# Width of the first-layer matmuls for the prompt units in the KV-compression stage

A Trainium2 kernel in raw Bass, reviewed for correctness before it was run.

## The reference

~~~python
import math
import jax, jax.numpy as jnp
from jax import lax
import numpy as np
D_MODEL = 1024
BATCH = 1
SEQ = 512
DEPTH = 2
DEC_BATCH = 8
DEC_SEQ = 1
PAST_LEN = 1024
PAGE_SIZE = 128
N_MIXERS = 2
N_NSA_LAYERS = (DEPTH + 1) // 2
N_SSM_LAYERS = DEPTH // 2
N_HEADS = 16
HEAD_DIM = 64
N_KV_HEADS = 4
GROUP = N_HEADS // N_KV_HEADS
CMP_BLOCK = 32
CMP_STRIDE = 16
CMP_RATIO = CMP_BLOCK // CMP_STRIDE
SEL_BLOCK = 64
TOP_N = 16
WINDOW = 512
Q_CHUNK = 64
ROPE_THETA = 10000.0
Q_W = N_HEADS * HEAD_DIM
KV_W = N_KV_HEADS * HEAD_DIM
IN_W = Q_W + 6 * KV_W + 3 * N_HEADS
SSM_GROUP = 16
SSM_GROUPS = D_MODEL // SSM_GROUP
SSM_STATE = 64
D_FF = 4 * D_MODEL
EPS = 1e-6
NEG = -1e30
FORCE = 1e9
kernel_name = 'nsa_s5_hybrid_decoder_step'
def rms_norm(x, g):
    xf = x.astype(jnp.float32)
    y = xf * lax.rsqrt(jnp.mean(xf * xf, axis=-1, keepdims=True) + EPS)
    return (y * g.astype(jnp.float32)).astype(x.dtype)
def rope(x, pos):
    half = HEAD_DIM // 2
    inv = ROPE_THETA ** (-jnp.arange(half, dtype=jnp.float32) / half)
    ang = pos.astype(jnp.float32)[:, None] * inv[None, :]
    cos = jnp.cos(ang)[None, :, None, :]
    sin = jnp.sin(ang)[None, :, None, :]
    xf = x.astype(jnp.float32)
    x1, x2 = xf[..., :half], xf[..., half:]
    return jnp.concatenate([x1 * cos - x2 * sin, x2 * cos + x1 * sin], axis=-1).astype(x.dtype)
def masked_softmax(s, mask):
    s = jnp.where(mask, s.astype(jnp.float32), NEG)
    m = jnp.max(s, axis=-1, keepdims=True)
    e = jnp.where(mask, jnp.exp(s - m), 0.0)
    return e / jnp.maximum(jnp.sum(e, axis=-1, keepdims=True), 1e-20)
def compress(raw, w1, w2, pe):
    b, l = raw.shape[0], raw.shape[1]
    n_sb = l // CMP_STRIDE
    nc = n_sb - CMP_RATIO + 1
    sb = raw[:, :n_sb * CMP_STRIDE].reshape(b, n_sb, CMP_STRIDE, N_KV_HEADS, HEAD_DIM)
    w1r = w1.reshape(CMP_RATIO, CMP_STRIDE, HEAD_DIM, HEAD_DIM)
    per = pe.reshape(CMP_RATIO, CMP_STRIDE, HEAD_DIM)
    parts = []
    for r in range(CMP_RATIO):
        pr = jnp.einsum('bnskd,sde->bnke', sb + per[r][None, None, :, None, :], w1r[r])
        parts.append(pr[:, r:r + nc])
    h = sum(parts[1:], parts[0])
    return jnp.einsum('bnke,ef->bnkf', jax.nn.gelu(h), w2)
def nsa_attend(q, q_rot, gates, q_pos, kc, vc, kblk, vblk, kw, vw, kw_pos):
    b, tq = q.shape[0], q.shape[1]
    scale = HEAD_DIM ** -0.5
    qg = q.reshape(b, tq, N_KV_HEADS, GROUP, HEAD_DIM)
    qrg = q_rot.reshape(b, tq, N_KV_HEADS, GROUP, HEAD_DIM)
    nc = kc.shape[1]
    c_start = jnp.arange(nc, dtype=jnp.int32) * CMP_STRIDE
    mask_c = (c_start + CMP_BLOCK - 1)[None, :] <= q_pos[:, None]
    s_c = jnp.einsum('bqkgd,bckd->bkgqc', qg, kc) * scale
    p_c = masked_softmax(s_c, mask_c)
    o_c = jnp.einsum('bkgqc,bckd->bqkgd', p_c.astype(vc.dtype), vc)
    nsel = kblk.shape[1]
    blk = jnp.arange(nsel, dtype=jnp.int32)
    s_start = blk * SEL_BLOCK
    overlap = ((c_start[:, None] < s_start[None, :] + SEL_BLOCK)
               & (c_start[:, None] + CMP_BLOCK > s_start[None, :])).astype(jnp.float32)
    imp = jnp.einsum('bkgqc,cs->bkqs', p_c, overlap)
    cur = q_pos // SEL_BLOCK
    forced = (blk[None, :] == 0) | (blk[None, :] == cur[:, None]) | (blk[None, :] == cur[:, None] - 1)
    causal = s_start[None, :] <= q_pos[:, None]
    imp = jnp.where(forced, FORCE, jnp.where(causal, imp, NEG))
    n_top = min(TOP_N, nsel)
    _, top = lax.top_k(imp, n_top)
    gather = jax.vmap(jax.vmap(lambda blocks, idx: blocks[idx]))
    k_sel = gather(jnp.moveaxis(kblk, 3, 1), top)
    v_sel = gather(jnp.moveaxis(vblk, 3, 1), top)
    k_pos = top[..., None] * SEL_BLOCK + jnp.arange(SEL_BLOCK, dtype=jnp.int32)
    mask_s = (k_pos <= q_pos[None, None, :, None, None]).reshape(b, N_KV_HEADS, 1, tq, n_top * SEL_BLOCK)
    s_s = jnp.einsum('bqkgd,bkqnpd->bkgqnp', qrg, k_sel) * scale
    p_s = masked_softmax(s_s.reshape(b, N_KV_HEADS, GROUP, tq, n_top * SEL_BLOCK), mask_s)
    o_s = jnp.einsum('bkgqm,bkqmd->bqkgd', p_s.astype(vblk.dtype),
                     v_sel.reshape(b, N_KV_HEADS, tq, n_top * SEL_BLOCK, HEAD_DIM))
    dist = q_pos[:, None] - kw_pos[None, :]
    mask_w = (dist >= 0) & (dist <= WINDOW) & (kw_pos[None, :] >= 0)
    s_w = jnp.einsum('bqkgd,blkd->bkgql', qrg, kw) * scale
    p_w = masked_softmax(s_w, mask_w)
    o_w = jnp.einsum('bkgql,blkd->bqkgd', p_w.astype(vw.dtype), vw)
    gk = gates.reshape(b, tq, N_KV_HEADS, GROUP, 3)[..., None]
    o = gk[..., 0, :] * o_c + gk[..., 1, :] * o_s + gk[..., 2, :] * o_w
    return o.reshape(b, tq, N_HEADS, HEAD_DIM)
def nsa_project(xn, w_in, pos):
    b, t = xn.shape[0], xn.shape[1]
    proj = jnp.einsum('btd,de->bte', xn, w_in)
    q = proj[..., :Q_W].reshape(b, t, N_HEADS, HEAD_DIM)
    kv = proj[..., Q_W:Q_W + 6 * KV_W].reshape(b, t, 6, N_KV_HEADS, HEAD_DIM)
    gates = jax.nn.sigmoid(proj[..., Q_W + 6 * KV_W:].astype(jnp.float32)).astype(xn.dtype)
    gates = gates.reshape(b, t, N_HEADS, 3)
    return (q, rope(q, pos), gates, kv[:, :, 0], kv[:, :, 1], rope(kv[:, :, 2], pos), kv[:, :, 3],
            rope(kv[:, :, 4], pos), kv[:, :, 5])
def nsa_prompt(xn, w_in, w_o, cmp_w1, cmp_w2, cmp_pe):
    b, t = xn.shape[0], xn.shape[1]
    pos = jnp.arange(t, dtype=jnp.int32)
    q, q_rot, gates, k_c, v_c, k_s, v_s, k_w, v_w = nsa_project(xn, w_in, pos)
    kc = compress(k_c, cmp_w1[0], cmp_w2[0], cmp_pe[0])
    vc = compress(v_c, cmp_w1[1], cmp_w2[1], cmp_pe[1])
    nsel = t // SEL_BLOCK
    kblk = k_s.reshape(b, nsel, SEL_BLOCK, N_KV_HEADS, HEAD_DIM)
    vblk = v_s.reshape(b, nsel, SEL_BLOCK, N_KV_HEADS, HEAD_DIM)
    pad = ((0, 0), (WINDOW, 0), (0, 0), (0, 0))
    kwp = jnp.pad(k_w, pad)
    vwp = jnp.pad(v_w, pad)
    n_chunks = t // Q_CHUNK
    def to_chunks(a):
        return jnp.moveaxis(a.reshape((b, n_chunks, Q_CHUNK) + a.shape[2:]), 1, 0)
    starts = jnp.arange(n_chunks, dtype=jnp.int32) * Q_CHUNK
    def chunk_fn(args):
        qc, qrc, gc, start = args
        q_pos = start + jnp.arange(Q_CHUNK, dtype=jnp.int32)
        kw = lax.dynamic_slice_in_dim(kwp, start, Q_CHUNK + WINDOW, axis=1)
        vw = lax.dynamic_slice_in_dim(vwp, start, Q_CHUNK + WINDOW, axis=1)
        kw_pos = start - WINDOW + jnp.arange(Q_CHUNK + WINDOW, dtype=jnp.int32)
        return nsa_attend(qc, qrc, gc, q_pos, kc, vc, kblk, vblk, kw, vw, kw_pos)
    o = lax.map(chunk_fn, (to_chunks(q), to_chunks(q_rot), to_chunks(gates), starts))
    o = jnp.moveaxis(o, 0, 1).reshape(b, t, Q_W)
    y = jnp.einsum('bte,ed->btd', o, w_o)
    kv_cmp = jnp.stack([k_c, v_c], axis=2)
    kv_sel = jnp.stack([k_s, v_s], axis=2)
    kv_win = jnp.stack([kwp[:, -WINDOW:], vwp[:, -WINDOW:]], axis=2)
    return y, kv_cmp, kv_sel, kv_win
def nsa_sample(xn, kv_cmp_pages, kv_sel_pages, kv_win_buf, page_table, w_in, w_o, cmp_w1, cmp_w2, cmp_pe):
    b, t = xn.shape[0], xn.shape[1]
    past = page_table.shape[1] * PAGE_SIZE
    pos = past + jnp.arange(t, dtype=jnp.int32)
    q, q_rot, gates, k_c, v_c, k_s, v_s, k_w, v_w = nsa_project(xn, w_in, pos)
    def gather_past(pages):
        return pages[page_table].reshape(b, past, 2, N_KV_HEADS, HEAD_DIM)
    cmp_new = jnp.stack([k_c, v_c], axis=2)
    cmp_all = jnp.concatenate([gather_past(kv_cmp_pages), cmp_new], axis=1)
    kc = compress(cmp_all[:, :, 0], cmp_w1[0], cmp_w2[0], cmp_pe[0])
    vc = compress(cmp_all[:, :, 1], cmp_w1[1], cmp_w2[1], cmp_pe[1])
    sel_new = jnp.stack([k_s, v_s], axis=2)
    sel_all = jnp.concatenate([gather_past(kv_sel_pages), sel_new], axis=1)
    l = past + t
    nsel = -(-l // SEL_BLOCK)
    sel_all = jnp.pad(sel_all, ((0, 0), (0, nsel * SEL_BLOCK - l), (0, 0), (0, 0), (0, 0)))
    sel_blk = sel_all.reshape(b, nsel, SEL_BLOCK, 2, N_KV_HEADS, HEAD_DIM)
    win_all = jnp.concatenate([kv_win_buf, jnp.stack([k_w, v_w], axis=2)], axis=1)
    kw_pos = past - WINDOW + jnp.arange(WINDOW + t, dtype=jnp.int32)
    o = nsa_attend(q, q_rot, gates, pos, kc, vc, sel_blk[:, :, :, 0], sel_blk[:, :, :, 1],
                   win_all[:, :, 0], win_all[:, :, 1], kw_pos)
    y = jnp.einsum('bte,ed->btd', o.reshape(b, t, Q_W), w_o)
    return y, cmp_new, sel_new, win_all[:, -WINDOW:]
def s5_mix(xn, h0, a_re, a_im, log_dt, b_re, b_im, c_re, c_im, d_skip, w_glu, b_glu):
    b, t = xn.shape[0], xn.shape[1]
    f32 = jnp.float32
    u = xn.astype(f32).reshape(b, t, SSM_GROUPS, SSM_GROUP)
    a = lax.complex(a_re.astype(f32), a_im.astype(f32))
    dt = jnp.exp(log_dt.astype(f32))[:, None]
    a_bar = jnp.exp(a * dt)
    b_bar = ((a_bar - 1.0) / a)[:, :, None] * lax.complex(b_re.astype(f32), b_im.astype(f32))
    c = lax.complex(c_re.astype(f32), c_im.astype(f32))
    bu = jnp.einsum('gnc,btgc->btgn', b_bar, u.astype(jnp.complex64))
    h_init = lax.complex(h0[:, 0].astype(f32), h0[:, 1].astype(f32))
    bu = bu.at[:, 0].add(a_bar[None] * h_init)
    a_seq = jnp.broadcast_to(a_bar, (1, t) + a_bar.shape)
    def combine(left, right):
        a_l, b_l = left
        a_r, b_r = right
        return a_r * a_l, a_r * b_l + b_r
    _, h = lax.associative_scan(combine, (a_seq, bu), axis=1)
    y = jnp.real(jnp.einsum('gcn,btgn->btgc', c, h)) + d_skip.astype(f32).reshape(SSM_GROUPS, SSM_GROUP) * u
    y = jax.nn.gelu(y.reshape(b, t, D_MODEL))
    out = y * jax.nn.sigmoid(y @ w_glu.astype(f32) + b_glu.astype(f32))
    h_last = h[:, -1]
    state = jnp.stack([jnp.real(h_last), jnp.imag(h_last)], axis=1)
    return out.astype(xn.dtype), state
def sq_relu_mlp(x, w1, w2):
    h = jax.nn.relu(x @ w1)
    return (h * h) @ w2
def setup_inputs(seed: int = 0) -> dict:
    key = jax.random.key(seed)
    ks = jax.random.split(key, 32)
    f32 = jnp.float32
    n_pages = PAST_LEN // PAGE_SIZE
    n_used = DEC_BATCH * n_pages
    n_pool = (5 * n_used + 3) // 4
    def nrm(k, shape, s):
        return jax.random.normal(k, shape, f32) * s
    kv_page_shape = (N_NSA_LAYERS, n_pool, PAGE_SIZE, 2, N_KV_HEADS, HEAD_DIM)
    ssm_shape = (N_SSM_LAYERS, SSM_GROUPS, SSM_STATE)
    return {
        'x_prompt': nrm(ks[0], (BATCH, SEQ, D_MODEL), 1.0),
        'x_sample': nrm(ks[1], (DEC_BATCH, DEC_SEQ, D_MODEL), 1.0),
        'cache_kv_cmp': nrm(ks[2], kv_page_shape, 1.0),
        'cache_kv_sel': nrm(ks[3], kv_page_shape, 1.0),
        'cache_kv_win': nrm(ks[4], (N_NSA_LAYERS, DEC_BATCH, WINDOW, 2, N_KV_HEADS, HEAD_DIM), 1.0),
        'state_ssm': nrm(ks[5], (N_SSM_LAYERS, DEC_BATCH, 2, SSM_GROUPS, SSM_STATE), 0.1),
        'page_table': jax.random.permutation(ks[6], n_pool)[:n_used].reshape(DEC_BATCH, n_pages).astype(jnp.int32),
        'norm_g': 1.0 + nrm(ks[7], (DEPTH, 4, D_MODEL), 0.02),
        'mlp_w1': nrm(ks[8], (DEPTH, D_MODEL, D_FF), D_MODEL ** -0.5),
        'mlp_w2': nrm(ks[9], (DEPTH, D_FF, D_MODEL), D_FF ** -0.5),
        'nsa_w_in': nrm(ks[10], (N_NSA_LAYERS, D_MODEL, IN_W), D_MODEL ** -0.5),
        'nsa_w_o': nrm(ks[11], (N_NSA_LAYERS, Q_W, D_MODEL), Q_W ** -0.5),
        'nsa_cmp_w1': nrm(ks[12], (N_NSA_LAYERS, 2, CMP_BLOCK * HEAD_DIM, HEAD_DIM), (CMP_BLOCK * HEAD_DIM) ** -0.5),
        'nsa_cmp_w2': nrm(ks[13], (N_NSA_LAYERS, 2, HEAD_DIM, HEAD_DIM), HEAD_DIM ** -0.5),
        'nsa_cmp_pe': nrm(ks[14], (N_NSA_LAYERS, 2, CMP_BLOCK, HEAD_DIM), 0.1),
        's5_a_re': -0.5 + nrm(ks[15], ssm_shape, 0.01),
        's5_a_im': math.pi * jnp.arange(SSM_STATE, dtype=f32) + nrm(ks[16], ssm_shape, 0.01),
        's5_log_dt': jax.random.uniform(ks[17], (N_SSM_LAYERS, SSM_GROUPS), f32, math.log(1e-3), math.log(1e-1)),
        's5_b_re': nrm(ks[18], (N_SSM_LAYERS, SSM_GROUPS, SSM_STATE, SSM_GROUP), (2 * SSM_GROUP) ** -0.5),
        's5_b_im': nrm(ks[19], (N_SSM_LAYERS, SSM_GROUPS, SSM_STATE, SSM_GROUP), (2 * SSM_GROUP) ** -0.5),
        's5_c_re': nrm(ks[20], (N_SSM_LAYERS, SSM_GROUPS, SSM_GROUP, SSM_STATE), 0.5),
        's5_c_im': nrm(ks[21], (N_SSM_LAYERS, SSM_GROUPS, SSM_GROUP, SSM_STATE), 0.5),
        's5_d': nrm(ks[22], (N_SSM_LAYERS, D_MODEL), 1.0),
        's5_w_glu': nrm(ks[23], (N_SSM_LAYERS, D_MODEL, D_MODEL), D_MODEL ** -0.5),
        's5_b_glu': nrm(ks[24], (N_SSM_LAYERS, D_MODEL), 0.01),
    }
def reference(x_prompt, x_sample, cache_kv_cmp, cache_kv_sel, cache_kv_win, state_ssm, page_table,
              norm_g, mlp_w1, mlp_w2, nsa_w_in, nsa_w_o, nsa_cmp_w1, nsa_cmp_w2, nsa_cmp_pe,
              s5_a_re, s5_a_im, s5_log_dt, s5_b_re, s5_b_im, s5_c_re, s5_c_im, s5_d, s5_w_glu, s5_b_glu):
    hp, hs = x_prompt, x_sample
    cmp_p, cmp_s, sel_p, sel_s, win_p, win_s, ssm_p, ssm_s = [], [], [], [], [], [], [], []
    for i in range(DEPTH):
        li = i // N_MIXERS
        g = norm_g[i]
        xp, xs = rms_norm(hp, g[0]), rms_norm(hs, g[0])
        if i % N_MIXERS == 0:
            yp, kc_p, ks_p, kw_p = nsa_prompt(xp, nsa_w_in[li], nsa_w_o[li], nsa_cmp_w1[li], nsa_cmp_w2[li], nsa_cmp_pe[li])
            ys, kc_s, ks_s, kw_s = nsa_sample(xs, cache_kv_cmp[li], cache_kv_sel[li], cache_kv_win[li], page_table,
                                              nsa_w_in[li], nsa_w_o[li], nsa_cmp_w1[li], nsa_cmp_w2[li], nsa_cmp_pe[li])
            cmp_p.append(kc_p)
            cmp_s.append(kc_s)
            sel_p.append(ks_p)
            sel_s.append(ks_s)
            win_p.append(kw_p)
            win_s.append(kw_s)
        else:
            h0p = jnp.zeros((hp.shape[0], 2, SSM_GROUPS, SSM_STATE), jnp.float32)
            yp, st_p = s5_mix(xp, h0p, s5_a_re[li], s5_a_im[li], s5_log_dt[li], s5_b_re[li], s5_b_im[li],
                              s5_c_re[li], s5_c_im[li], s5_d[li], s5_w_glu[li], s5_b_glu[li])
            ys, st_s = s5_mix(xs, state_ssm[li], s5_a_re[li], s5_a_im[li], s5_log_dt[li], s5_b_re[li], s5_b_im[li],
                              s5_c_re[li], s5_c_im[li], s5_d[li], s5_w_glu[li], s5_b_glu[li])
            ssm_p.append(st_p)
            ssm_s.append(st_s)
        hp = hp + rms_norm(yp, g[1])
        hs = hs + rms_norm(ys, g[1])
        hp = hp + rms_norm(sq_relu_mlp(rms_norm(hp, g[2]), mlp_w1[i], mlp_w2[i]), g[3])
        hs = hs + rms_norm(sq_relu_mlp(rms_norm(hs, g[2]), mlp_w1[i], mlp_w2[i]), g[3])
    return (hp, hs, jnp.stack(cmp_p), jnp.stack(cmp_s), jnp.stack(sel_p), jnp.stack(sel_s),
            jnp.stack(win_p), jnp.stack(win_s), jnp.stack(ssm_p), jnp.stack(ssm_s))
_drawn_inputs = setup_inputs
def setup_inputs(seed=0):
    import zlib
    import numpy as np
    out = dict(_drawn_inputs(seed))
    spreads = {}
    factors = {'s5_a_re': 11.87, 's5_b_glu': 26.266}
    for name, (base, spread) in spreads.items():
        noise = np.random.default_rng([zlib.crc32(name.encode()), seed]).standard_normal(out[name].shape)
        drawn = base * np.exp(spread * noise) if base else spread * noise
        out[name] = __import__('jax').numpy.asarray(drawn.astype(out[name].dtype))
    for name, factor in factors.items():
        out[name] = (out[name] * factor).astype(out[name].dtype)
    return out
~~~

## The kernel before

This version passed the check below.

Parts that the change does not touch are left out, as marked.

~~~python
from contextlib import ExitStack, contextmanager
import numpy as np
import concourse.bass as bass
from concourse import mybir
F32 = mybir.dt.float32
I32 = mybir.dt.int32
ACT = mybir.ActivationFunctionType
ALU = mybir.AluOpType
AX = mybir.AxisListType
P = 128
D = 1024
SEQ = 512
NB = 8
T = SEQ + NB
HALF = T // 2
KD = D // P
QT = SEQ // P
DFF = 4 * D
KF = DFF // P
NH, HD, NKV, GRP = 16, 64, 4, 4
KVW = NKV * HD
ROW = 2 * KVW
PAST, PAGE = 1024, 128
NPAGE = PAST // PAGE
POOL_PAGES = (5 * NB * NPAGE + 3) // 4
WIN = 512
STRIDE = 16
NSUB = PAST // STRIDE
NCS = NSUB - 1
NSUBP = SEQ // STRIDE
NCP = NSUBP - 1
SELB = 64
NSEL = PAST // SELB + 1
SCALE = HD ** -0.5
EPS = 1e-6
BIG = 1e30
G, CH, NS = 64, 16, 64
GP = G // 2
L = 8
NCH = SEQ // L
def constants():
# ... lines 42 to 50 left out
    cos_t = np.tile(cos.T, (4, 1))
    sin_t = np.tile(np.concatenate([-sin.T, sin.T]), (2, 1))
# ... lines 53 to 71 left out
class Core:
    def __init__(self, nc, ctx, dram):
        self.nc, self.ctx, self.dram, self.sems = nc, ctx, dram, []
        self.psum = ctx.enter_context(nc.psum_tensor("psum", [P, 8, 512], F32))
    def buf(self, name, shape, dt=F32, ctx=None):
        return (ctx or self.ctx).enter_context(self.nc.sbuf_tensor(name, shape, dt))
    def place(self, name, shape, offset, dt=F32):
        return self.nc.alloc_sbuf_tensor_at(name, shape, dt, offset=self.base + offset)
    def sem(self, name):
        self.sems.append(self.nc.alloc_semaphore(name=name))
# ... lines 82 to 93 left out
CK = 8
NG = 512
MF = D // P
# ... lines 97 to 99 left out
PASSES = 3
KC = CK // 2
def stage_out_mlp(c, layer, w_mix, x, y, places, first, tables):
    nc, ps = c.nc, c.psum
    A_FILLS = 2 * MF
    GROUPS_U = DFF // NG
    PAIRS = 2 * (GROUPS_U - 1)
    MOVED = PAIRS - 3
    NCHUNK = KF // CK
    STEPS = PASSES * NCHUNK
    LAST = MF - 2
    TABLE_AT = {0: 0, 1: 1, 2: 2, 4: 3, 5: 4, 6: 5, 8: 6, 9: 7}
# ... lines 112 to 155 left out
    LAST_BANKS = {(0, 0): 0, (0, 1): 1, (1, 0): 2, (1, 1): 6}
    SUM_BANKS = {"mix": (0, 4), "down": (7, 4)}
    H_BANKS = (5, 0)
# ... lines 159 to 177 left out
    with nc.Block() as block:
# ... lines 179 to 221 left out
        def _(pe):
# ... lines 223 to 329 left out
            UP_USE = {1: 6, 3: 7, 2: 2, 4: 2, 6: 2, 7: 2}
# ... lines 331 to 703 left out
def stage_glu_mlp(c, layer, w_mix, x, y, places, first, bias):
    nc, ps = c.nc, c.psum
    A_FILLS = 2 * MF
    GROUPS_U = DFF // NG
    PAIRS = 2 * (GROUPS_U - 1)
    NCHUNK = KF // CK
    STEPS = PASSES * NCHUNK
    LAST = MF - 2
# ... lines 712 to 749 left out
    LAST_BANKS = {(0, 0): 0, (0, 1): 1, (1, 0): 2, (1, 1): 6}
    SUM_BANKS = {"mix": (0, 4), "down": (7, 4)}
    Y_BANKS = [(3, 5), (0, 1), (3, 5), (0, 1), (7, 2)]
# ... lines 753 to 1250 left out
def stage_project(c):
# ... lines 1252 to 1254 left out
    HN = NG // 2
# ... lines 1256 to 1280 left out
    with ExitStack() as mine:
# ... lines 1282 to 1293 left out
        ORDER_KV = (1, 2, 0)
        def bank_of(n):
            return (n + 4) % 6
        KH, TH = KD // 2, SEQ // 2
        TILES_KV = (2, 3, 4, 0, 1)
        JOINS = ((0, 1, 2, 5), (1, 1, 3, 1), (2, 1, 4, 2), (3, 2, 5, 3), (1, 1, 5, 3), (2, 2, 6, 4), (1, 1, 7, 5))
# ... lines 1300 to 1562 left out
                    nc.vector.tensor_sub(w_s3[:, 1], w_part(i, 1, 1), w_s3[:, 0]).then_inc(w_summed, 1)
                    nc.vector.tensor_sub(w_s3[:, 2], w_part(i, 1, 1), w_part(i, 0, 1)).then_inc(w_summed, 1)
                    dve.wait_ge(w_summed, 4 * i + 2)
                    nc.vector.tensor_sub(w_s4, w_s3[:, 1], w_part(i, 1, 0)).then_inc(w_summed, 1)
                def join_kv(i, b):
                    corners = kv_part(b, 0, 0), kv_part(b, 0, 1), kv_part(b, 1, 0), kv_part(b, 1, 1)
                    dve.wait_ge(first_copied, i + 1)
                    for n, (out, old, product, bank) in enumerate(JOINS):
                        if n == 6 and i < 2:
                            sum_w(i + 1)
                        if n == 6 and b == 0:
                            dve.wait_ge(gates_kept, QT + 1)
                            for rows, ts in ((slice(0, P), slice(0, QT)), (slice(0, NB), slice(QT, QT + 1))):
                                linked(nc.vector.tensor_scalar_add(c.gates[rows, ts, :], c.gates[rows, ts, :], 1.0))
                                linked(nc.vector.reciprocal(c.gates[rows, ts, :], c.gates[rows, ts, :]))
                        dve.wait_ge(kv_filled, 7 * i + product)
                        if n in (2, 3, 6):
                            dve.wait_ge(kv_joined, 7 * i + (n if n < 6 else 5))
                        nc.vector.tensor_tensor(corners[out], corners[old], kv_bank(bank), ALU.subtract if product == 6 else ALU.add).then_inc(kv_joined, 1)
                dve.wait_ge(rs_kept, 1)
                dve.wait_ge(table_landed, 32)
                dve.wait_ge(c.h_stored, 16)
                for m in range(KD):
                    for h in range(2):
                        step, cols = 2 * m + h, slice(h * HALF, (h + 1) * HALF)
                        dve.wait_ge(filled, step + 1)
                        nc.vector.tensor_mul(c.qT[:, m, cols], ps[:, bank_of(step), 0:HALF], rs[:, cols]).then_inc(q_kept, 1)
                    if m >= 1:
                        dve.wait_ge(q_kept, 2 * m)
                        rope_q(m - 1)
                    if 2 <= m < 6:
                        sum_x(m - 2)
                    if m == 6:
                        sum_w(0)
                dve.wait_ge(q_kept, 2 * KD)
                rope_q(KD - 1)
                dve.wait_ge(roped, KD)
                dve.wait_ge(s5_turned, 1)
                nc.vector.tensor_copy(c.al[:], ps[:, 6, 0:2 * P].rearrange("p (i x) -> p i x", i=2)[:, :, 0:G + GP]).then_inc(s5_kept, 1)
                nc.vector.tensor_copy(c.cols[:], ps[:, 6, 2 * P:2 * P + KD]).then_inc(s5_kept, 1)
                for i, b in enumerate(ORDER_KV):
                    join_kv(i, b)
                    for at, t in enumerate(TILES_KV):
                        n = rows_of(t)
                        if t == QT:
                            dve.wait_ge(row_kept, i + 1)
                        elif t >= 2:
                            dve.wait_ge(kv_scaled, 4 * i + t - 1)
                        else:
                            dve.wait_ge(kv_scaled, 4 * i + t + 3)
                        if b == 0:
                            dve.sem_inc(roped, 1)
                            continue
                        k = c.kv[0:n, t, b, 0:KVW].rearrange("p (h s d) -> p h s d", s=2, d=HD // 2)
                        tv = tmp[0:n, 0:KVW].rearrange("p (h s d) -> p h s d", s=2, d=HD // 2)
                        def table(i, heads):
                            return rope[0:n, t, i, :].unsqueeze(1).to_broadcast([n, heads, HD // 2])
                        linked(nc.vector.tensor_mul(tv[:, :, 0, :], k[:, :, 1, :], table(1, NKV)))
                        linked(nc.vector.tensor_mul(tv[:, :, 1, :], k[:, :, 0, :], table(1, NKV)))
                        for s in range(2):
                            linked(nc.vector.tensor_mul(k[:, :, s, :], k[:, :, s, :], table(0, NKV)))
                        linked(nc.vector.tensor_sub(k[:, :, 0, :], k[:, :, 0, :], tv[:, :, 0, :]))
                        nc.vector.tensor_add(k[:, :, 1, :], k[:, :, 1, :], tv[:, :, 1, :]).then_inc(roped, 1)
                        dve.wait_ge(roped, 8 + i * (QT + 1) + at + 1)
RQ = 6
def compress_buffers(c, ctx):
    c.cmp_raw = c.buf("cmp_raw", [P, 2, 4, ROW], ctx=ctx)
    c.cmp_w1 = c.buf("cmp_w1", [P, 2, STRIDE, 2, HD], ctx=ctx)
    c.cmp_w2 = c.buf("cmp_w2", [HD, 2, 2, HD], ctx=ctx)
    c.cmp_pe_rows = c.buf("cmp_pe_rows", [4 * STRIDE, HD], ctx=ctx)
    c.cmp_w_ready, c.cmp_landed = c.sem("cmp_w_ready"), [c.sem(f"cmp_landed{s}") for s in range(RQ)]
def quad_slot(c, g):
    s = g % RQ
    return c.cmp_raw[:, s] if s < 2 else (c.xT, c.hT)[s // 2 - 1][:, s % 2 * 4:s % 2 * 4 + 4, 0:ROW]
def load_quad(c, sp, g):
    pages = c.dram["cache_kv_cmp"][0].rearrange("g t s h d -> g t (s h d)")
    for j in range(4):
        page = sp.value_load(c.pages[0:1, 4 * g + j:4 * g + j + 1], min_val=0, max_val=POOL_PAGES - 1)
        sp.dma_start(quad_slot(c, g)[:, j, :], pages[bass.ds(page, 1)].rearrange("g t x -> (g t) x"))\
            .then_inc(c.cmp_landed[g % RQ], 16)
def compress_first_loads(c, sp):
    for kv in range(2):
        w = c.dram["nsa_cmp_w1"][0, kv].rearrange("(r t d) e -> r d t e", r=2, d=HD)
        for r in range(2):
            for copy in range(2):
                sp.dma_start(c.cmp_w1[copy * HD:(copy + 1) * HD, kv, :, r], w[r]).then_inc(c.cmp_w_ready, 16)
        for d in range(2):
            sp.dma_start(c.cmp_w2[:, kv, d], c.dram["nsa_cmp_w2"][0, kv]).then_inc(c.cmp_w_ready, 16)
    sp.dma_start(c.cmp_pe_rows[:], c.dram["nsa_cmp_pe"][0].rearrange("v a d -> (v a) d")).then_inc(c.cmp_w_ready, 16)
    for g in range(2):
        load_quad(c, sp, g)
def stage_compress(c, cache):
    nc, ps = c.nc, c.psum
    units, quads = NB // 2 + 1, 4
    steps = 2 * units
    w_ready, landed, pe_turned = c.cmp_w_ready, c.cmp_landed, c.sem("cmp_pe_turned")
    raw, w1, w2, pe_rows = c.cmp_raw, c.cmp_w1, c.cmp_w2, c.cmp_pe_rows
    turned, kept, summed = c.sem("cmp_turned"), [c.sem("cmp_kept_dve"), c.sem("cmp_kept_act")], c.sem("cmp_summed")
    shifted, added, gelued = c.sem("cmp_shifted"), c.sem("cmp_added"), c.sem("cmp_gelued")
    out_filled, out_kept, bias_done, pe_kept = (c.sem(f"cmp_{x}") for x in ("out_filled", "out_kept", "bias_done", "pe_kept"))
    bias_kept, pads_ready = c.sem("cmp_bias_kept"), c.sem("cmp_pads_ready")
    queries_pool, new_keys_pe, new_keys_dve = sample_query_parts(c)
    with ExitStack() as mine:
        xt = c.buf("cmp_xt", [P, 2, STRIDE, 2 * P], ctx=mine)
        PE0 = 2 * NSUBP
        bias = c.buf("cmp_bias", [P, 2, 2], ctx=mine)
        tmp = c.buf("cmp_tmp", [HD, 2, 512], ctx=mine)
        gel = c.buf("cmp_gelu", [HD, 2, 512], ctx=mine)
        def shape_of(i):
            return (quads, 2, NSUB, NCS) if i >= 2 else (1, 1, NSUBP, NCP)
        turns = [(i, q) for i in range(steps) for q in range(shape_of(i)[0])]
        first = [min(n for n, x in enumerate(turns) if x[0] == i) for i in range(steps)] + [len(turns)]
        uses = [u for i in range(steps + 1)
                for u in [("turn", n) for n in range(first[i], first[min(i + 1, steps)])] + [("tail", i - 2)] * (i >= 2)]
        uses.append(("tail", steps - 1))
        def pair_of(use):
            return uses.index(use) % 2 * 2
        def wait_kept(eng, n):
            for e in range(2):
                eng.wait_ge(kept[e], n)
        def wait_pair(eng, use):
            at = uses.index(use)
            if at >= 2:
                what, n = uses[at - 2]
                if what == "turn":
                    wait_kept(eng, n + 1)
                else:
                    eng.wait_ge(out_kept, n + 1)
        def empty(eng, copy, n, z):
            i, q = turns[n]
            if n == first[i] and i >= 2:
                eng.wait_ge(summed, i - 1)
            eng.wait_ge(turned, n + 1)
            nq, w = shape_of(i)[0], 4 * PAGE // STRIDE
            for hp in range(2):
                at = hp * nq * w + q * w
                ins = copy(xt[:, i % 2, :, at:at + w].rearrange("p t (j o x) -> p o t j x", j=4, o=2)[:, z],
                           ps[:, pair_of(("turn", n)) + z, hp * 2 * P:(hp + 1) * 2 * P].rearrange("p (j x t) -> p t j x", j=4, t=STRIDE))
            ins.then_inc(kept[z], 1)
        def quad_read(g):
            return turns.index((2 * (g // quads + 1) + 1, g % quads)) + 1
        with nc.Block() as block:
            @block.gpsimd
            def _(pool):
                nc.gpsimd.memset(tmp[:], 0.0).then_inc(pads_ready, 1)
                queries_pool(pool)
                cache.read_table(pool, "pool")
            @block.sync
            def _(sp):
                for g in range(2, NB * NPAGE // 4):
                    if g == 4:
                        sp.wait_ge(c.h_stored, 16)
                    if g >= RQ:
                        sp.wait_ge(turned, quad_read(g - RQ))
                    load_quad(c, sp, g)
                written, count = c.kv_written
                sp.wait_ge(written, count)
            @block.tensor
            def _(pe):
                new_keys_pe(pe)
                pe.wait_ge(w_ready, 16 * 13)
                nc.tensor.transpose(ps[0:HD, 7, 0:4 * STRIDE], pe_rows[:], c.ident[0:4 * STRIDE, 0:4 * STRIDE]).then_inc(pe_turned, 1)
                def tail(i):
                    kv = i % 2
                    nq, nb, per, nk = shape_of(i)
                    pe.wait_ge(gelued, i + 1)
                    wait_pair(pe, ("tail", i))
                    bank, g, cols = pair_of(("tail", i)), gel[:, i % 2, :], NKV * nb * per
                    if kv == 0:
                        mm = nc.tensor.matmul(ps[:, bank, 0:cols], w2[:, 0].rearrange("e a f -> e (a f)"), g[:, 0:cols], start=True, stop=True)
                    else:
                        for x in range(cols // P):
                            mm = nc.tensor.matmul(ps[:, bank, x * HD:(x + 1) * HD], g[:, x * P:(x + 1) * P], w2[:, 1, 0, :], start=True, stop=True)
                    mm.then_inc(out_filled, 1)
                def turn(n):
                    i, q = turns[n]
                    u, kv = divmod(i, 2)
                    g = (u - 1) * quads + q
                    if u >= 1 and kv == 0:
                        pe.wait_ge(landed[g % RQ], 64 * (g // RQ + 1))
                    wait_pair(pe, ("turn", n))
                    pair = pair_of(("turn", n))
                    for hp in range(2):
                        cols = slice(kv * KVW + hp * P, kv * KVW + hp * P + P)
                        for j in range(4):
                            src = quad_slot(c, g)[:, j, cols] if u >= 1 else c.kv[:, j, 0, cols]
                            for z in range(2):
                                rows, at = slice(z * HD, (z + 1) * HD), (hp * 4 + j) * HD
                                mm = nc.tensor.transpose(ps[:, pair + z, at:at + HD], src[rows], c.ident[rows, rows])
                    mm.then_inc(turned, 1)
                def product(i, t):
                    nq, nb, per, nk = shape_of(i)
                    cols = 2 * nb * per
                    if t == 0:
                        wait_kept(pe, first[i + 1])
                        if i < 2:
                            pe.wait_ge(pe_kept, i + 1)
                        if i >= 2:
                            pe.wait_ge(added, i - 1)
                    for z in range(2):
                        n = cols + 2 if i < 2 and z == 0 else cols
                        mm = nc.tensor.matmul(ps[:, 4 + i % 2 * 2 + z, 0:n], w1[z * HD:(z + 1) * HD, i % 2, t].rearrange("p r e -> p (r e)"),
                                              xt[z * HD:(z + 1) * HD, i % 2, t, 0:n], start=(t == 0), stop=(t == STRIDE - 1))
                    if t == STRIDE - 1:
                        mm.then_inc(summed, 1)
                for i in range(steps + 1):
                    done = 0
                    here = range(first[i], first[i + 1]) if i < steps else range(0)
                    for k, n in enumerate(here):
                        turn(n)
                        if i >= 1:
                            upto = STRIDE * (k + 1) // len(here)
                            for t in range(done, upto):
                                product(i - 1, t)
                            done = upto
                    if i >= 1:
                        for t in range(done, STRIDE):
                            product(i - 1, t)
                    if i >= 2:
                        tail(i - 2)
                keep_awake(c, 4, 4)
                tail(steps - 1)
                keep_awake(c, 4, 4)
            @block.scalar
            def _(act):
                def finish(i):
                    kv = i % 2
                    nq, nb, per, nk = shape_of(i)
                    cols = NKV * nb * per
                    if i < 2:
                        act.wait_ge(bias_kept, i + 1)
                    if i == 0:
                        act.wait_ge(pads_ready, 1)
                    act.wait_ge(summed, i + 1)
                    if i >= 2:
                        act.wait_ge(gelued, i - 1)
                    t = tmp[:, i % 2, 0:cols].rearrange("p (a z b n) -> p z a b n", z=2, a=2, b=nb)
                    for z in range(2):
                        bank = ps[HD:P, 4 + i % 2 * 2 + z, 0:2 * nb * per].rearrange("p (a b n) -> p a b n", a=2, b=nb)
                        ins = nc.scalar.activation(t[:, z, :, :, 0:nk], bank[:, :, :, 1:1 + nk], ACT.Identity, bias=bias[HD:P, 1, kv:kv + 1])
                    ins.then_inc(shifted, 1)
                    act.wait_ge(added, i + 1)
                    if i >= 2:
                        act.wait_ge(out_filled, i - 1)
                    nc.scalar.activation(gel[:, i % 2, 0:cols], tmp[:, i % 2, 0:cols], ACT.Gelu_apprx_tanh).then_inc(gelued, 1)
                for i in range(steps):
                    for n in range(first[i], first[i + 1]):
                        empty(act, nc.scalar.copy, n, 1)
                    if i >= 1:
                        finish(i - 1)
                finish(steps - 1)
            @block.vector
            def _(dve):
                new_keys_dve(dve)
                dve.wait_ge(pe_turned, 1)
                for kv in range(2):
                    nc.vector.tensor_copy(xt[0:HD, kv, :, PE0:PE0 + 2], ps[0:HD, 7, kv * 2 * STRIDE:(kv + 1) * 2 * STRIDE].rearrange("p (r t) -> p t r", r=2))\
                        .then_inc(pe_kept, 1)
                def keep_bias(kv):
                    dve.wait_ge(summed, kv + 1)
                    bank = ps[:, 4 + 2 * kv, PE0:PE0 + 2]
                    nc.vector.tensor_copy(bias[HD:P, 0, kv:kv + 1], bank[0:HD, 0:1]).then_inc(bias_done, 1)
                    dve.wait_ge(bias_done, kv + 1)
                    nc.vector.tensor_add(bias[HD:P, 1, kv:kv + 1], bank[HD:P, 1:2], bias[HD:P, 0, kv:kv + 1]).then_inc(bias_kept, 1)
                def copy_out(i):
                    u, kv = divmod(i, 2)
                    nq, nb, per, nk = shape_of(i)
                    dve.wait_ge(out_filled, i + 1)
                    bank = ps[:, pair_of(("tail", i)), :]
                    if kv == 0:
                        v = bank[:, 0:NKV * nb * per].rearrange("p (h b n) -> p h b n", h=NKV, b=nb)
                        if u == 0:
                            nc.vector.tensor_copy(c.kcp[:], v[:, :, 0, 0:nk]).then_inc(out_kept, 1)
                        else:
                            for half in range(2):
                                for a in range(2):
                                    ins = nc.vector.tensor_copy(c.kcs[half * HD:(half + 1) * HD, a, 2 * u - 2:2 * u, :],
                                                                v[half * HD:(half + 1) * HD, 2 * a + half, :, 0:nk])
                            ins.then_inc(out_kept, 1)
                    elif u == 0:
                        for h in range(NKV):
                            ins = nc.vector.tensor_copy(c.vcp[0:nk, h * HD:(h + 1) * HD], bank[h * per:h * per + nk, 0:HD])
                        ins.then_inc(out_kept, 1)
                    else:
                        for b in range(nb):
                            ins = nc.vector.tensor_copy(c.vcs[0:nk, 2 * u - 2 + b, :], bank[b * per:b * per + nk, 0:KVW])
                        ins.then_inc(out_kept, 1)
                def add(i):
                    nq, nb, per, nk = shape_of(i)
                    dve.wait_ge(shifted, i + 1)
                    t = tmp[:, i % 2, 0:NKV * nb * per].rearrange("p (a z b n) -> p z a b n", z=2, a=2, b=nb)
                    for z in range(2):
                        bank = ps[0:HD, 4 + i % 2 * 2 + z, 0:2 * nb * per].rearrange("p (a b n) -> p a b n", a=2, b=nb)
                        ins = nc.vector.tensor_add(t[:, z, :, :, 0:nk], bank[:, :, :, 0:nk], t[:, z, :, :, 0:nk])
                    ins.then_inc(added, 1)
                for i in range(steps):
                    for n in range(first[i], first[i + 1]):
                        empty(dve, nc.vector.tensor_copy, n, 0)
                    if 1 <= i <= 2:
                        keep_bias(i - 1)
                    if i >= 1:
                        add(i - 1)
                    if i >= 2:
                        copy_out(i - 2)
                add(steps - 1)
                copy_out(steps - 2)
                copy_out(steps - 1)
KP = 32
def stage_prompt_attention(c, cache):
    nc, ps = c.nc, c.psum
    NU = NH // 2 * 2 * QT
    LAG, LAG_PV = 4, 6
    PR = 5
    ORDER = (3, 0, 2, 1)
    k_turned, k_kept, spread = c.sem("att_k_turned"), [c.sem("att_k_kept_dve"), c.sem("att_k_kept_act")], c.sem("attc_spread")
    cleared, v_spread = c.sem("attc_cleared"), c.sem("attc_v_spread")
    c_scored, c_masked, c_least, c_subbed, c_exped, c_link, c_weight, c_scaled, c_turned, c_kept = (
        c.sem(f"attc_{x}") for x in ("scored", "masked", "least", "subbed", "exped", "link", "weight", "scaled", "turned", "kept"))
    scored, lowered, exped, recip = (c.sem(f"att_{x}") for x in ("scored", "lowered", "exped", "recip"))
    scaled, turned = ([c.sem(f"att_{x}_{par}") for par in ("even", "odd")] for x in ("scaled", "turned"))
    kept = [c.sem(f"att_kept_{half}") for half in ("first", "second")]
    o_filled, o_kept = c.sem("att_o_filled"), c.sem("att_o_kept")
    with ExitStack() as mine:
        kT = c.buf("att_kT", [P, 2, NKV, SEQ], ctx=mine)
        kcz = c.buf("attc_kcz", [P, NKV, 2, KP], ctx=mine)
        vcz = c.buf("attc_vcz", [P, NKV, 2, P], ctx=mine)
        pr = c.buf("att_p", [P, PR, 2, SEQ], ctx=mine)
        pT = c.buf("att_pT", [P, 2, 2, QT, SEQ], ctx=mine)
        low = c.buf("att_low", [P, PR, 2], ctx=mine)
        tot = c.buf("att_tot", [P, PR, 2], ctx=mine)
        clow = c.buf("attc_low", [P, NKV, QT * GRP], ctx=mine)
        ctot = c.buf("attc_tot", [P, NKV, QT * GRP], ctx=mine)
        old = c.qT[:].rearrange("p k t -> p (k t)")
        sc = old[:, 0:NKV * SEQ].rearrange("p (h x) -> p h x", h=NKV)
        pcT = old[:, NKV * SEQ:2 * NKV * SEQ].rearrange("p (h x) -> p h x", h=NKV)
        def rows_k(h):
            return sc[:, h].rearrange("p (t g k) -> p (t g) k", t=QT, k=KP)
        def wide(x):
            return x.unsqueeze(2).to_broadcast([P, QT * GRP, KP])
        def score_bank(n, par):
            return (2 * n + par) % 3
        def turn_bank(n, z):
            return 3 + n % 2 * 2 + z
        def turned_back(n, z):
            hp, kind, i = unit(n)
            src = ps[:, turn_bank(n, z), :].rearrange("p (w j q) -> p w j q", w=2, q=HD)[:, :, 0:i + 1]
            return pT[:, kind, :, 0:i + 1, i * P + z * HD:i * P + (z + 1) * HD], src
        def unit(n):
            return n // (2 * QT), n // QT % 2, ORDER[n % QT]
        with nc.Block() as block:
            @block.tensor
            def _(pe):
                def scores(n):
                    hp, kind, i = unit(n)
                    if n >= 1:
                        pe.wait_ge(lowered, 2 * n - 1)
                    for par in range(2):
                        rows = slice(par * HD, par * HD + HD)
                        mm = nc.tensor.matmul(ps[:, score_bank(n, par), 0:(i + 1) * P], c.qrT[rows, hp, i * P:(i + 1) * P],
                                              kT[rows, kind, hp // 2, 0:(i + 1) * P], start=True, stop=True)
                    mm.then_inc(scored, 1)
                def turn(n):
                    hp, kind, i = unit(n)
                    for par in range(2):
                        pe.wait_ge(scaled[par], n + 1)
                        if n >= 2:
                            pe.wait_ge(kept[par], n - 1)
                    for par in range(2):
                        for j in range(i + 1):
                            for z in range(2):
                                rows, at = slice(z * HD, (z + 1) * HD), (par * QT + j) * HD
                                mm = nc.tensor.transpose(ps[:, turn_bank(n, z), at:at + HD], pr[rows, n % PR, par, j * P:(j + 1) * P],
                                                         c.ident[rows, rows])
                        mm.then_inc(turned[par], 1)
                def values(n, part):
                    hp, kind, i = unit(n)
                    h = hp // 2
                    if kind == 0 and part == 0:
                        if hp >= 1:
                            pe.wait_ge(o_kept, hp)
                        if hp % 2 == 0:
                            pe.wait_ge(c_kept, h + 1)
                    for par in range(2):
                        pe.wait_ge(kept[par], n + 1)
                    for j in range(2 * part, 2 * part + 2):
                        for par in range(2):
                            mm = nc.tensor.matmul(ps[par * HD:(par + 1) * HD, 7, j * P:SEQ],
                                                  c.kv[:, j, 1 + kind, KVW + h * HD:KVW + (h + 1) * HD],
                                                  pT[:, kind, par, j, j * P:SEQ], start=(kind == 0 and j == 0), stop=False)
                    if part == 0:
                        return
                    if kind == 1:
                        if hp == 0:
                            pe.wait_ge(v_spread, GRP)
                        mm = nc.tensor.matmul(ps[:, 7, :], vcz[:, h, hp % 2], pcT[:, h, :], start=False, stop=True)
                    mm.then_inc(o_filled, 1)
                def turn_c(h):
                    pe.wait_ge(c_scaled, h + 1)
                    if h >= 1:
                        pe.wait_ge(o_kept, 2 * h)
                    for t in range(QT):
# ... lines 1964 to 2162 left out
NKC = PAST // P
NWC = WIN // P
NC_S = NKC + NWC
# ... lines 2166 to 2197 left out
class SampleCache:
    PARTS = (2, 0, 1)
    OWN = {"sp": (0, 1, 4, 5), "pool": (2, 3, 6, 7)}
# ... lines 2201 to 2267 left out
def stage_sample_attention(c, cache):
    nc, ps = c.nc, c.psum
    PARTS = cache.PARTS
    KT = 6
# ... lines 2272 to 2278 left out
    with ExitStack() as mine:
# ... lines 2280 to 2293 left out
        NSET = 12
        OUT = (2, 5)
# ... lines 2296 to 2550 left out
MAGIC = 1.5 * 2.0 ** 23
TWO_PI = 2.0 * np.pi
QK = GP // KD
XCOLS = NCH + 2 * NB
YCOLS = NCH + NB
LC = L * CH
# ... lines 2557 to 2571 left out
class SsmTables:
    def __init__(self, c):
        nc = c.nc
        self.c, at = c, c.place
        self.scratch_k = nc.dram_tensor("scratch_k", (G, CH, (2 * L - 1) * CH), F32, kind="Internal").ap()
        self.scratch_m = nc.dram_tensor("scratch_m", (P, KD, 2 * QK * LC), F32, kind="Internal").ap()
        self.scratch_t = nc.dram_tensor("scratch_t", (P, G, LC), F32, kind="Internal").ap()
        self.scratch_v = nc.dram_tensor("scratch_v", (P, KD, 2 * QK * P), F32, kind="Internal").ap()
# ... lines 2580 to 2908 left out
class Ssm:
# ... lines 2910 to 2956 left out
    def pe(self, pe):
        c, nc, ps, ut, z, tz = self.c, self.c.nc, self.c.psum, self.ut, self.z, self.tz
        U = 0
        Z = (2, 4, 2, 6, 4, 2, 6, 6)
        S = (6, 4, 2, 6, 4, 2, 6, 6)
        Y = (0, 0, 0, 2, 0, 2, 0, 2)
        TURN = 4
# ... lines 2964 to 3194 left out
    def dve(self, dve):
        c, nc, ps, rot, rs = self.c, self.c.nc, self.c.psum, self.c.rot, self.rs
        t2, xs = self.t2, self.xs
        Z = (2, 4, 2, 6, 4, 2, 6, 6)
        S = (6, 4, 2, 6, 4, 2, 6, 6)
# ... lines 3200 to 3306 left out
def program(nc, dram):
    with ExitStack() as ctx:
# ... lines 3309 to 3326 left out
        c.scratch_h = nc.dram_tensor("scratch_h", (P, KD * T), F32, kind="Internal").ap()
        c.h_back = nc.alloc_semaphore(name="h_back")
        c.w_first = c.place("l0_w0", [P, CK, NG], 153984)
        c.w_next = c.place("l1_w0", [P, CK, NG], 132608)
        c.w_first_landed, c.w_next_landed = (nc.alloc_semaphore(name=f"l{i}_w_landed0") for i in range(2))
# ... lines 3332 to 3347 left out
OUTPUTS = [
# ... lines 3349 to 3354 left out
def kernel(**inputs):
# ... lines 3356 to 3359 left out
    for name, value in [*inputs.items(), *constants().items()]:
        a = np.ascontiguousarray(value)
        arrays[f"in_{name}"] = a
        dram[name] = nc.dram_tensor(f"in_{name}", a.shape, mybir.dt.from_np(a.dtype), kind="ExternalInput").ap()
    for name, shape in OUTPUTS:
        dram[name] = nc.dram_tensor(f"out_{name}", shape, F32, kind="ExternalOutput").ap()
# ... lines 3366 to 3369 left out
~~~

## The change

The compression stage multiplies transposed K/V sub-blocks by `w1`, one matmul per token offset and row half, and accumulates over 16 offsets in PSUM. The two prompt steps (`i < 2`) used a narrow moving operand of 64 columns, plus two for the positional-encoding bias on one half. The change gives both halves of those steps one uniform 128-column operand. That covers the data columns and the bias columns together and makes the prompt matmuls a full tile wide.

~~~diff
--- before.py
+++ after.py
@@ -1759,9 +1759,9 @@
                             pe.wait_ge(pe_kept, i + 1)
                         if i >= 2:
                             pe.wait_ge(added, i - 1)
                     for z in range(2):
-                        n = cols + 2 if i < 2 and z == 0 else cols
+                        n = P if i < 2 else cols
                         mm = nc.tensor.matmul(ps[:, 4 + i % 2 * 2 + z, 0:n], w1[z * HD:(z + 1) * HD, i % 2, t].rearrange("p r e -> p (r e)"),
                                               xt[z * HD:(z + 1) * HD, i % 2, t, 0:n], start=(t == 0), stop=(t == STRIDE - 1))
                     if t == STRIDE - 1:
                         mm.then_inc(summed, 1)
~~~

## The check

The check is the build for the chip, then a run in the instruction-level simulator with its race detector on. The run must end, and the outputs must be finite and agree with the reference within bounds. The ways it can end:

A. it passes
B. a data race: two accesses to the same memory (SBUF, PSUM or DRAM) that nothing orders, a PSUM bank conflict among them
C. a semaphore race: a wait that different increments can meet, or an increment or clear that is not ordered with a wait and can change what the wait sees
D. deadlock or hang: instructions wait on each other for ever, whether the build finds the cycle, the simulator stops, or the run times out
E. NaN or inf turns up in an output or on the way
F. wrong values: finite, but they differ from the reference by more than the check allows
G. a read of memory that was never written or still holds another tile's data, or an access out of bounds
H. the build refuses the kernel: no space, an operand or instruction that the hardware rules do not allow, or a check of the builder such as low-precision accumulation
I. the chip stops the program with an error

## The review, before the run

**Columns read against columns written (least trust).** For `i < 2`, `shape_of` gives `(1, 1, 32, 31)`, so `cols = 2*1*32 = 64` and `PE0 = 64`. The moving operand is now `xt[z * HD:(z + 1) * HD, i % 2, t, 0:n]` with `n = 128`.

There are three possible writers of `xt` before this read:
- `empty` with `nq = 1`, `w = 32` writes at `at = 0` and `at = 32`. DVE and ACT each take one `o` half, so columns 0..63 are full on all 128 partitions.
- The DVE bias copy writes `xt[0:HD, kv, :, PE0:PE0 + 2]`: columns 64 and 65, partitions 0..63 only.
- `empty` for `i = 2, 3` fills all 256 columns. It first waits `eng.wait_ge(summed, i - 1)`, so it comes after the last product of step 0 or 1 in the same slot.

Nothing else writes `xt`. The pool's `memset` covers `tmp` only. At `product(0, 0)`, `z = 0` therefore reads 62 unwritten columns (66..127), and `z = 1` reads 64 (64..127 on partitions 64..127). This repeats for all 16 values of `t` in both slots.

The old expression `cols + 2 if i < 2 and z == 0 else cols` matched the written set exactly, down to the missing bias columns in the upper half. The `tmp` memset, which makes pads safe for the Gelu, shows the same care elsewhere.

**Could it be harmless?** Each moving column feeds only its own PSUM column. Garbage would land in columns 66..127 of banks 4 and 6, and 64..127 of banks 5 and 7. `finish` and `add` read `0:2 * nb * per`, that is 0..63, and `keep_bias` reads 64..65 of banks 4 and 6. No output value is affected, so wrong values are unlikely.

The read itself remains. `xt` is allocated freshly in `mine`. Its bytes are either never written, which the simulator fills with NaN, or left over from a buffer of an earlier stage, which it refuses to read. A pass needs finite leftovers over the whole range and no ownership check on these tensors. The hidden buffer lists of `stage_project` cannot settle what was there.

**Bias values.** Columns 64..65 on the `z = 0` half are still accumulated over all 16 `t`, behind `pe.wait_ge(pe_kept, i + 1)`. Safe.

**Write after read on `xt`.** The wider read ends before `summed` reaches `i + 1`, and the `i + 2` writers wait on exactly that count. Safe.

**PSUM.** 128 fp32 columns are 512 bytes of a 2 KiB bank. `start=(t == 0)` already cleared the written-bits of the whole bank, as the Trainium skill's PSUM page states, so the zero region is unchanged. Bank 7 also holds the turned `pe_rows` in columns 0..63. DVE has read them before `pe_kept` reaches 2, which `product(1, 0)` waits for. The next use of a bank pair waits `added`. Safe.

**Earlier PSUM users.** `new_keys_dve` is issued before the DVE copies that raise `kept[0]`, and `wait_kept(pe, first[i + 1])` precedes the first product. The wider output adds no unordered pair in the code shown.

**Semaphores.** No increment or wait changes. `summed` still rises once per step on the last `z = 1` matmul. Deadlock and semaphore races are closed.

**Legality.** Slices stay inside the 256-column row. The moving width is below 512 and the dtypes are unchanged.

The likely first failure is the first prompt product touching `xt` past column 65. NaN reported on the way is the second reading of the same event.

A 20%, B 3%, C 1%, D 1%, E 14%, F 2%, G 57%, H 1%, I 1%.
Forecast: G.

## The result

The version read memory that it had not written, or went out of bounds.

~~~text
RuntimeError: Attempt to read data for sbuf tensor cmp_xt (id: 54) accessed memory that's potentially conflicting with
  - proj_w (line 77, 
~~~

## The repair

A later version passed the same check. Against the failing version:

~~~diff
--- before.py
+++ after.py
@@ -1754,21 +1754,24 @@
                     nq, nb, per, nk = shape_of(i)
                     cols = 2 * nb * per
                     if t == 0:
                         wait_kept(pe, first[i + 1])
                         if i < 2:
                             pe.wait_ge(pe_kept, i + 1)
                         if i >= 2:
                             pe.wait_ge(added, i - 1)
                     for z in range(2):
-                        n = P if i < 2 else cols
-                        mm = nc.tensor.matmul(ps[:, 4 + i % 2 * 2 + z, 0:n], w1[z * HD:(z + 1) * HD, i % 2, t].rearrange("p r e -> p (r e)"),
-                                              xt[z * HD:(z + 1) * HD, i % 2, t, 0:n], start=(t == 0), stop=(t == STRIDE - 1))
+                        moving = xt[z * HD:(z + 1) * HD, i % 2, t, 0:cols]
+                        if i < 2:
+                            moving = bass.AP(moving.tensor, moving.offset, [list(moving.ap[0]), [2 - 2 * z, 2], [1, cols]])
+                        out = ps[:, 4 + i % 2 * 2 + z, 0:2 * cols if i < 2 else cols]
+                        mm = nc.tensor.matmul(out, w1[z * HD:(z + 1) * HD, i % 2, t].rearrange("p r e -> p (r e)"),
+                                              moving, start=(t == 0), stop=(t == STRIDE - 1))
                     if t == STRIDE - 1:
                         mm.then_inc(summed, 1)
                 for i in range(steps + 1):
                     done = 0
                     here = range(first[i], first[i + 1]) if i < steps else range(0)
                     for k, n in enumerate(here):
                         turn(n)
                         if i >= 1:
                             upto = STRIDE * (k + 1) // len(here)
@@ -1814,19 +1817,19 @@
             @block.vector
             def _(dve):
                 new_keys_dve(dve)
                 dve.wait_ge(pe_turned, 1)
                 for kv in range(2):
                     nc.vector.tensor_copy(xt[0:HD, kv, :, PE0:PE0 + 2], ps[0:HD, 7, kv * 2 * STRIDE:(kv + 1) * 2 * STRIDE].rearrange("p (r t) -> p t r", r=2))\
                         .then_inc(pe_kept, 1)
                 def keep_bias(kv):
                     dve.wait_ge(summed, kv + 1)
-                    bank = ps[:, 4 + 2 * kv, PE0:PE0 + 2]
+                    bank = ps[:, 4 + 2 * kv, 2 * PE0 - 2:2 * PE0]
                     nc.vector.tensor_copy(bias[HD:P, 0, kv:kv + 1], bank[0:HD, 0:1]).then_inc(bias_done, 1)
                     dve.wait_ge(bias_done, kv + 1)
                     nc.vector.tensor_add(bias[HD:P, 1, kv:kv + 1], bank[HD:P, 1:2], bias[HD:P, 0, kv:kv + 1]).then_inc(bias_kept, 1)
                 def copy_out(i):
                     u, kv = divmod(i, 2)
                     nq, nb, per, nk = shape_of(i)
                     dve.wait_ge(out_filled, i + 1)
                     bank = ps[:, pair_of(("tail", i)), :]
                     if kv == 0:
~~~

## Which parts matter

Each of these was run through the same check:

- only the part of the repair at lines 1763 to 1765 (from `n = P if i < 2 else cols`) of the failing version: gave wrong values ("output 0 (1, 512, 1024): relative error 5.604e-01 (under 2e-2 is asked for); farthest at (0, 248, 231): 11.450066566467285 for 0.460498571395874 / output 1 (8, 1, 1024): relative error 6.020e-01 (under 2e-2 is asked for); farthest at (1, 0, 608): 10.361092567443848 for 1.9195317029953003 / output 2 (1, 1, 512, 2, 4, 64): relative error 2.345e-06 (under 2e-2 is asked for); farthest at (0, 0, 311, 1, 1, 19): 3.598863363265991 for 3.5988879203796387")
- only the part of the repair at lines 1823 to 1823 (from `bank = ps[:, 4 + 2 * kv, PE0:PE0 + 2]`) of the failing version: read memory that it had not written, or went out of bounds, as before

## Why

**The fault.** The changed line `n = P if i < 2 else cols` widens the prompt matmuls beyond the data that exists in `xt`. For `i < 2`, `shape_of` returns `(1, 1, NSUBP, NCP)`, so `cols = 2 * 1 * 32 = 64`, while `n` is now 128.

Before the products of these two steps, two writers have touched each `xt` slot:
- The `empty` calls on DVE and ACT together fill columns 0..63 on all 128 partitions.
- The DVE copy into `xt[0:HD, kv, :, PE0:PE0 + 2]` fills columns 64 and 65 on partitions 0..63 only.

So `xt[z * HD:(z + 1) * HD, i % 2, t, 0:n]` reads columns 66..127 unwritten for `z == 0`, and columns 64..127 unwritten for `z == 1`. The steps with `i >= 2` fill all 256 columns, but in `empty` they wait `eng.wait_ge(summed, i - 1)`, which comes after the prompt product in the same slot.

Those SBUF bytes had an earlier owner. The tool reports a read of `cmp_xt` that potentially conflicts with `proj_w`. It therefore refused the read as stale rather than finding NaN. By the pe code order, the first such read is `product(0, 0)` with `z == 0`. The message as printed names neither the instruction nor the columns.

**The repair.** The edit in `product` removes the refused read: the narrow `moving` slice and the rebuilt access pattern, with a new `out` to match. For `i < 2` the pattern is `[[2 - 2 * z, 2], [1, cols]]`:
- `z == 0` streams columns 0..63 and then 2..65. The bias columns 64 and 65 arrive as output columns 126 and 127.
- `z == 1` has a step of 0 and streams columns 0..63 twice.

Every column read has been written on the partitions read. The output stays 128 wide. This is a cure, because the read of foreign bytes is gone. The output columns that hold repeats are read by nobody.

The change to `keep_bias`, `2 * PE0 - 2:2 * PE0` (126:128), does not touch the refused read. Run alone, it gave the same failure as before. It is still needed with the new pattern. Without it `keep_bias` reads output columns 64 and 65, which now hold the products of data columns 2 and 3.

The run of the `product` part alone shows this. The read fault was gone, but outputs 0 and 1 had relative errors of 5.604e-01 and 6.020e-01. The wrong bias enters `finish` for every step of its `kv`, both prompt and sample, which explains why both outputs move. Output 2, the prompt's uncompressed K/V, stayed at 2.345e-06.

**Another way.** The old expression `n = cols + 2 if i < 2 and z == 0 else cols` is in the version that passed, so restoring it is also a cure, at the narrower width. Clearing columns 64..127 of `xt` on all partitions should also satisfy the checker, if the clear is ordered before the bias copy into columns 64 and 65 and before the products (not run).

**Not settled.** The tool text is cut off after `proj_w (line 77, `, so further conflicting buffers may have been listed. The allocation of `proj_w` is in lines left out. What the wider matmul gains is not shown by any run.

## On a chip

By the code, probably only the checker objects: the stale bytes would reach PSUM columns 66..127 (64..127 for `z == 1`), nothing in the code shown reads those columns, and later groups with `start=(t == 0)` overwrite them. This rests on the column ranges in `finish`, `add` and `keep_bias`, and on the Trainium skill's TensorE page, which describes the moving operand as streamed column by column against a fixed stationary operand; no chip run is shown.

## The review in hindsight

The review named both the cause and the letter. The deciding step was listing all three writers of `xt` and setting them against the new width. It found `cols = 2*1*32 = 64`, bias columns 64 and 65 on partitions 0..63 only, and later filling held back by `summed`. From that it counted 62 unwritten columns for `z = 0` and 64 for `z = 1`.

It also separated a harmless result from a legal read: "No output value is affected, so wrong values are unlikely. The read itself remains." That kept it from resting on the fact that nobody consumes the extra columns.

It left open whether the bytes would be NaN or belong to an earlier buffer. The message settled that with `proj_w`, in line with the forecast of G over E. No real flaw shows in the argument.

## What to carry to other kernels

When a change widens a matmul operand, list every writer of the source buffer that is ordered before the read, with its columns and partitions, and check that the new width is covered on each partition half separately. Output columns that nobody reads do not excuse reading their inputs: the simulator refused this read although no consumer used the result. When a wider operand is rebuilt from repeated columns, follow the useful columns to their new output positions; the repair without the matching change in `keep_bias` gave wrong values.
